# A change to a kernel

A Trainium2 kernel in raw Bass. Each change is traced through the code before it is run; then its result is given, and at the end why.

## The inputs

From the reference program:

~~~python
D_MODEL = 1024
BATCH = 1
SEQ = 1024
DEPTH = 1
DEC_BATCH = 1
DEC_SEQ = 64
PAST_LEN = 1024
CHUNK = 64
WINDOW = 128
WINDOW_CHUNKS = WINDOW // CHUNK
HEAD_DIM = 64
ATTN_HEADS = 8
KV_HEADS = 2
ATTN_GROUP = ATTN_HEADS // KV_HEADS
RET_HEADS = 8
RET_HEAD_DIM = 64
ATTN_WIDTH = ATTN_HEADS * HEAD_DIM
KV_WIDTH = KV_HEADS * HEAD_DIM
RET_WIDTH = RET_HEADS * RET_HEAD_DIM
MIX_WIDTH = ATTN_WIDTH + RET_WIDTH
IN_WIDTH = ATTN_WIDTH + 2 * KV_WIDTH + 4 * RET_WIDTH
PEER_HEADS = 8
PEER_KEYS = 128
PEER_EXPERTS = PEER_KEYS * PEER_KEYS
PEER_QDIM = 256
PEER_HALF = PEER_QDIM // 2
PEER_TOPK = 16
PEER_BLOCK = 128
EPS = 1e-6
NEG_INF = -1e30
kernel_name = "hymba_swa_retention_peer_stream_step"
_drawn_inputs = setup_inputs
def setup_inputs(seed: int = 0) -> dict:
    key = jax.random.key(seed)
    ks = jax.random.split(key, 18)
    f32 = jnp.float32
    nrm = lambda k, shape, scale: jax.random.normal(k, shape, f32) * scale
    return {
        "x_prompt": nrm(ks[0], (BATCH, SEQ, D_MODEL), 1.0),
        "x_sample": nrm(ks[1], (DEC_BATCH, DEC_SEQ, D_MODEL), 1.0),
        "cache_attn_k": nrm(ks[2], (DEPTH, DEC_BATCH, WINDOW, KV_HEADS, HEAD_DIM), 1.0),
        "cache_attn_v": nrm(ks[3], (DEPTH, DEC_BATCH, WINDOW, KV_HEADS, HEAD_DIM), 1.0),
        "state_ret": nrm(ks[4], (DEPTH, DEC_BATCH, RET_HEADS, RET_HEAD_DIM, RET_HEAD_DIM), 1.0),
        "attn_norm_g": 1.0 + nrm(ks[5], (DEPTH, D_MODEL), 0.01),
        "w_in": nrm(ks[6], (DEPTH, D_MODEL, IN_WIDTH), D_MODEL ** -0.5),
        "attn_sinks": nrm(ks[7], (DEPTH, ATTN_HEADS), 0.5),
        "ret_norm_g": 1.0 + nrm(ks[8], (DEPTH, RET_WIDTH), 0.01),
        "w_out": nrm(ks[9], (DEPTH, MIX_WIDTH, D_MODEL), MIX_WIDTH ** -0.5),
        "ffn_norm_g": 1.0 + nrm(ks[10], (DEPTH, D_MODEL), 0.01),
        "peer_w_q": nrm(ks[11], (DEPTH, D_MODEL, PEER_HEADS * PEER_QDIM), D_MODEL ** -0.5),
        "peer_sub_keys": nrm(ks[12], (DEPTH, PEER_HEADS, 2, PEER_KEYS, PEER_HALF), PEER_HALF ** -0.5),
        "peer_u": nrm(ks[13], (DEPTH, PEER_EXPERTS, D_MODEL), D_MODEL ** -0.5),
        "peer_v": nrm(ks[14], (DEPTH, PEER_EXPERTS, D_MODEL), 0.5),
        "final_norm_g": 1.0 + nrm(ks[15], (D_MODEL,), 0.01),
    }
def setup_inputs(seed=0):
    import zlib
    import numpy as np
    out = dict(_drawn_inputs(seed))
    spreads = {}
    factors = {'attn_sinks': 77.236, 'ret_norm_g': 55.908, 'final_norm_g': 187.697, 'ffn_norm_g': 20.294}
    for name, (base, spread) in spreads.items():
        noise = np.random.default_rng([zlib.crc32(name.encode()), seed]).standard_normal(out[name].shape)
        drawn = base * np.exp(spread * noise) if base else spread * noise
        out[name] = __import__('jax').numpy.asarray(drawn.astype(out[name].dtype))
    for name, factor in factors.items():
        out[name] = (out[name] * factor).astype(out[name].dtype)
    return out
~~~

## The kernel

This version passes the check below. Parts that the changes do not touch are left out, as marked.

~~~python
from contextlib import ExitStack
import numpy as np
import concourse.bass as bass
from concourse import mybir
ALU = mybir.AluOpType
ACT = mybir.ActivationFunctionType
F32 = mybir.dt.float32
I32 = mybir.dt.int32
U32 = mybir.dt.uint32
AX_X = mybir.AxisListType.X
P = 128
D = 1024
KC = D // P
CHUNK = 64
WINDOW = 128
HD = 64
HEADS = 8
KVH = 2
RH = 8
AW = HEADS * HD
KVW = KVH * HD
RW = RH * HD
IN_W = AW + 2 * KVW + 4 * RW
C_KA, C_VA = AW, AW + KVW
C_QR = AW + 2 * KVW
C_KR, C_VR, C_GT = C_QR + RW, C_QR + 2 * RW, C_QR + 3 * RW
PH = 8
NKEY = 128
TOPK = 16
HC = 2 * PH
EPS = 1e-6
SLOTS = PH * TOPK
PROMPT_BLOCKS = 8
NBLK = PROMPT_BLOCKS + 1
SAMPLE = PROMPT_BLOCKS
MASKED_DIST = 1e30 * 256
WCOLS = 512
N_IN, N_OUT, N_Q = -(-IN_W // WCOLS), D // WCOLS, 2 * PH * 128 // WCOLS
WRING = 3
EARLY = 4
# ... lines 41 to 43 left out
WTBUF = 2
WORK = 6144
RING = 14
# ... lines 47 to 54 left out
W_PIECES = pieces()
# ... lines 56 to 61 left out
SLOPES = [2.0 ** (-8.0 * (h + 1) / HEADS) for h in range(HEADS)]
# ... lines 63 to 73 left out
PHASES = [
# ... lines 75 to 86 left out
PIECE = 16
# ... lines 88 to 94 left out
class Planner:
# ... lines 96 to 126 left out
    def phase(self, us, vs, split, share):
# ... lines 128 to 131 left out
        begun = self.count
# ... lines 133 to 144 left out
    for blocks, us, vs in PHASES:
# ... lines 146 to 159 left out
class Pace:
    NORM, PIECE, ATTN, PEER = 6, 7.2, 55, 105
    BEGUN_PEER = (58, 103)
    SPARE = 6
    def __init__(self, blocks, items):
        g = len(blocks)
        begun = blocks == PHASES[1][0]
# ... lines 167 to 183 left out
        self.begun = begun
# ... lines 185 to 190 left out
def shape_constants():
# ... lines 192 to 197 left out
    scale = HD ** -0.5
# ... lines 199 to 201 left out
    gin = np.zeros((P, RH // 2, P))
    gout = np.zeros((P, 2, RH))
    gblk = np.zeros((P, 2, RH // 2))
    for h in range(RH):
        g = np.exp(lg[h])
        decay[:, h % 2, h // 2] = np.where(seen, g ** np.abs(i - j), 0.0) * scale
        half = slice(HD * (h % 2), HD * (h % 2) + HD)
# ... lines 209 to 218 left out
def hymba_peer_program(nc, x_prompt, x_sample, cache_attn_k, cache_attn_v, state_ret, attn_norm_g, w_in,
# ... lines 220 to 225 left out
    def w_piece(n):
        name, p, half = W_PIECES[n]
# ... lines 228 to 235 left out
    with ExitStack() as ctx:
# ... lines 237 to 243 left out
        dist, ident, iota16 = cv[0], cv[6], cv[5]
        decay = cv[1].rearrange("p (e a i) -> p e a i", e=2, a=RH // 2)
        gin = cv[2].rearrange("p (a i) -> p a i", i=P)
        gout = cv[3].rearrange("p (s h) -> p s h", s=2)
# ... lines 248 to 251 left out
        g_ret = sb("g_ret", [P, RW])
        sinks = sb("sinks", [P, HEADS])
        wbuf = sb("wbuf", [P, WRING, KC // 2 * WCOLS])
        keysT = sb("keysT", [P, HC, NKEY])
        ring = sb("ring", [P, RING, D])
        x_in = sb("x_in", [P, 2, D])
        h_nat = sb("h_nat", [P, D])
# ... lines 259 to 264 left out
        early = ring[:, 2:5, :].rearrange("p r n -> p (r n)")
        x_of = {0: ring[:, 0, :]}
        act_of = {0: ring[:, 1, :].rearrange("p (k t) -> p k t", t=P)}
        proj_of, pq_of = {0: early[:, 0:IN_W]}, {0: early[:, 0:HC * P]}
        for blocks, _, _ in PHASES[1:]:
            for g, b in enumerate(blocks):
                x_of[b], act_of[b] = x_in[:, g, :], actT[:, g]
                proj_of[b] = wide[:, g * IN_W:(g + 1) * IN_W]
# ... lines 273 to 279 left out
        KW = WINDOW + P
        scores = part(HEADS * KW).rearrange("p (h k) -> p h k", h=HEADS)
        qT = part(AW).rearrange("p (j q) -> p j q", q=P)
        qrT = part(RW).rearrange("p (a q) -> p a q", q=P)
        krT = part(RW).rearrange("p (a q) -> p a q", q=P)
        qrTs = part(RW).rearrange("p (a q) -> p a q", q=P)
        k_dec = part(RW)
        gate_e = part(RW)
        retP = part(RH * P).rearrange("p (e a i) -> p e a i", e=2, a=RH // 2)
        off[0] = HEADS * KW
        probsT = part(HEADS * KW).rearrange("p (h s q) -> p h s q", h=HEADS, s=2)
# ... lines 291 to 296 stand in the diff
        top_f = part(HC * TOPK).rearrange("p (c k) -> p c k", k=TOPK)
        pos_f = part(2 * SLOTS).rearrange("p (s n) -> p s n", s=2)
        half_f = part(2 * SLOTS).rearrange("p (s n) -> p s n", s=2)
        expert_f = part(SLOTS)
        top_v = part(HC * TOPK).rearrange("p (c k) -> p c k", k=TOPK)
        best_v = part(PH * TOPK).rearrange("p (h k) -> p h k", k=TOPK)
        top_i = part(HC * TOPK).bitcast(U32).rearrange("p (c k) -> p c k", k=TOPK)
# ... lines 304 to 309 left out
        cache_kT = sb("cache_kT", [P, WINDOW])
        kT_win = sb("kT_win", [P, WINDOW + P])
        v_prev = sb("v_prev", [P, KVW])
        cache_k = sb("cache_k", [P, KVW])
        cache_v = sb("cache_v", [P, KVW])
        state = sb("state", [P, RH // 2, 2 * HD])
        state_s = sb("state_s", [P, RH // 2, HD])
        state_p = sb("state_p", [P, RH // 2, HD])
        stats = sb("stats", [P, 8, HEADS])
        row_max, neg_max, sink_e, den, rden, r_sum, r_var, r_std = (stats[:, i, :] for i in range(8))
# ... lines 320 to 323 left out
        u_gate = sb("u_gate", [P, UBUF, SLOTS])
        hidden = sb("hidden", [P, SLOTS])
        weight = sb("weight", [P, SLOTS])
        weightT = sb("weightT", [P, WTBUF, P])
        spread = sb("spread", [P, 2 * PIECE * 32 + 31])
        x1_v = sb("x1_v", [P, D])
# ... lines 330 to 335 stand in the diff
        keys_in = sem("keys_in")
        x_landed = [sem(f"x_landed{g}") for g in range(3)]
        w_landed = [sem(f"w_landed{i}") for i in range(WRING)]
        x1_stored = [sem(f"x1_stored{g}") for g in range(3)]
        sample_packed = sem("sample_packed")
        x1_in = sem("x1_in")
# ... lines 342 to 345 left out
        vec_step = sem("vec_step")
        act_step = sem("act_step")
        cleared = sem("cleared")
# ... lines 349 to 351 left out
        kv_carried = sem("kv_carried")
# ... lines 353 to 355 left out
        in_done, proj_ready = sem("in_done"), sem("proj_ready")
        qk_tr, qk_ready = sem("qk_tr"), sem("qk_ready")
        scores_done, scores_read = sem("scores_done"), sem("scores_read")
        max_ready, exp_ready, gate_exp = sem("max_ready"), sem("exp_ready"), sem("gate_exp")
        ret_done, retP_ready = sem("ret_done"), sem("retP_ready")
        or_done, kv_done, or_read = sem("or_done"), sem("kv_done"), sem("or_read")
        state_ready = sem("state_ready")
        var_ready, sd_ready = sem("var_ready"), sem("sd_ready")
        probs_tr, probsT_ready = sem("probs_tr"), sem("probsT_ready")
        ctx_done, mixed_ready = sem("ctx_done"), sem("mixed_ready")
        mix_tr, mixT_ready = sem("mix_tr"), sem("mixT_ready")
# ... lines 367 to 397 left out
        class Chain:
            def __init__(self, eng, own):
                self.eng, self.own, self.count, self.last = eng, own, {}, None
            def put(self, ins, signal=None):
                signal = signal or self.own
                ins.then_inc(signal, 1)
                self.count[signal.name] = self.count.get(signal.name, 0) + 1
                self.last = (signal, self.count[signal.name])
            def settle(self):
                self.eng.wait_ge(*self.last)
# ... lines 408 to 420 left out
        def _(sp):
            def load_piece(blocks, n):
# ... lines 423 to 425 left out
                elif n >= WRING:
                    name, p, half = W_PIECES[n - WRING]
                    if half == 0:
                        firsts = sum(h == 0 for _, _, h in W_PIECES[:n - WRING + 1])
                        grp = next(i for i, phase in enumerate(PHASES) if phase[0] == blocks)
                        sp.wait_ge(half_used, grp * (N_IN - 1 + N_OUT + N_Q) + firsts)
                    elif name == "w_in":
                        sp.wait_ge(in_done, N_IN * b0 + (p + 1) * G)
# ... lines 434 to 458 left out
            def store_window_and_state(b):
                T = rows(b)
                sp.wait_ge(proj_ready, N_IN * NBLK)
                for c, old, dst_p, dst_s in ((C_KA, cache_k, new_k_prompt, new_k_sample),
                                             (C_VA, cache_v, new_v_prompt, new_v_sample)):
                    dst = (dst_s if b == SAMPLE else dst_p)[0, 0].rearrange("t h d -> t (h d)")
                    sp.dma_start(dst[WINDOW - T:WINDOW, :], proj_of[b][0:T, c:c + KVW]).then_inc(side_stored, 16)
                    if b == SAMPLE:
                        sp.wait_ge(cache_in, 64)
                        sp.dma_start(dst[0:WINDOW - T, :], old[T:WINDOW, :]).then_inc(side_stored, 16)
                sp.wait_ge(state_ready, b + 1)
                dst = (new_s_sample if b == SAMPLE else new_s_prompt)[0, 0].rearrange("(a e) d f -> e d a f", e=2)
                for e in range(2):
                    half = slice(HD * e, HD * e + HD)
                    src = state[half, :, half] if b == SAMPLE else state_p[half, :, :]
                    sp.dma_start(dst[e], src).then_inc(side_stored, 16)
            th = Threader(nothing)
            for n_phase, (blocks, _, _) in enumerate(PHASES):
# ... lines 477 to 483 left out
                if b0 == 0:
                    load_x(0)
                    sp.dma_start(const[:], tables).then_inc(consts_in, 16)
                    for t, src in ((g_attn, attn_norm_g[0]), (g_ffn, ffn_norm_g[0]), (g_ret, ret_norm_g[0]),
                                   (sinks, attn_sinks[0]), (g_fin, final_norm_g)):
                        sp.dma_start(t[:], src.partition_broadcast(P)).then_inc(consts_in, 16)
# ... lines 490 to 494 left out
                    for e in range(2):
                        half = slice(HD * e, HD * e + HD)
                        sp.dma_start(state_s[half, :, :], old[e]).then_inc(cache_in, 16)
# ... lines 498 to 524 left out
        def _(pool):
            pool.memset(spread[:], 0.0).then_inc(cleared, 1)
            pool.memset(weight[:], 0.0).then_inc(cleared, 1)
            pool.memset(state[:, :, :], 0.0).then_inc(cleared, 1)
# ... lines 529 to 558 left out
        def _(act):
            ch = Chain(act, act_step)
            copy = nc.scalar.copy
# ... lines 562 to 586 left out
            def spread_out(v, piece):
# ... lines 588 to 592 left out
                else:
                    act.wait_ge(cleared, 3)
                at = n % 2 * PIECE * 32
                dst = spread[:, at:at + PIECE * 32].rearrange("p (r j c) -> p r j c", j=groups, c=32)[:, :, :, 31]
                if v != SAMPLE:
                    src = weightT[:, v % WTBUF, :].rearrange("p (j r) -> p r j", j=groups)[:, piece * runs:(piece + 1) * runs, :]
                    ch.put(copy(dst, src), spread_ready)
                else:
                    for half in (slice(0, 64), slice(64, 128)):
                        src = weightT[half, v % WTBUF, half].rearrange("p (j r) -> p r j", j=groups)
                        src = src[:, piece * runs:(piece + 1) * runs, :]
# ... lines 604 to 611 left out
            def square_sum(b, g, ms, sd, sq):
# ... lines 613 to 615 left out
                ch.put(nc.scalar.activation(junk[0:T, :], x_of[b][0:T, :], ACT.Square,
                                            accum_out=norm_s[0:T, g:g + 1]), sq)
                act.wait_ge(ms, b + 1)
                ch.put(nc.scalar.activation(norm_s[0:T, 4 + g:5 + g], norm_s[0:T, 2 + g:3 + g], ACT.Sqrt), sd)
            def four(bank, T):
                return ps[:, bank, :].rearrange("p (c t) -> p c t", c=4)[:, :, 0:T]
            def squares_1(blocks):
                for g, b in enumerate(blocks):
                    th.step("norm1", g)
                    act.wait_ge(x_landed[place(b)], 16 * len(sharing(b)))
                    if b == 0:
                        act.wait_ge(cleared, 3)
                    square_sum(b, g, ms1_ready, sd1_ready, sq1_ready)
            def h_copied(g, b):
                T = rows(b)
                th.step("norm1", g, 0.5)
                for i in range(2):
                    act.wait_ge(h_tr, 2 * b + i + 1)
                    ch.put(copy(act_of[b][:, 4 * i:4 * i + 4, 0:T], four(i, T)), hT_ready)
            def projected(blocks, chunks):
                G = len(blocks)
                for p in chunks:
                    for g, b in enumerate(blocks):
                        m = p * G + g
                        th.step("w_in", p * G, (G + g + 1) / 2)
                        act.wait_ge(in_done, N_IN * blocks[0] + m + 1)
                        T = rows(b)
                        end = min((p + 1) * WCOLS, IN_W)
                        dst, src = proj_of[b][0:T, p * WCOLS:end], ps[0:T, 2 + m % 2, 0:end - p * WCOLS]
                        if p == 0:
                            for v in range(KVH):
                                heads = proj_of[b][0:T, 0:AW].rearrange("p (j v d) -> p j v d", v=KVH, d=HD)[:, :, v, :]
                                part_v = src[:, v * AW // KVH:(v + 1) * AW // KVH].rearrange("p (j d) -> p j d", d=HD)
                                ch.put(copy(heads, part_v), proj_ready if v else None)
                        else:
                            ch.put(copy(dst, src), proj_ready)
            th = Threader(item)
            for n_phase, (blocks, _, _) in enumerate(PHASES):
                th.phase(n_phase)
                G = len(blocks)
                if not G:
                    th.rest()
                    continue
                b0 = blocks[0]
                begun = blocks == following
                if not begun:
                    squares_1(blocks)
                if b0 == 0:
                    for i in range(4):
                        act.wait_ge(keys_tr, i + 1)
                        ch.put(copy(keysT[:, 4 * i:4 * i + 4, :], four(i, P)), keys_ready)
                    act.wait_ge(cache_tr, 1)
                    ch.put(copy(cache_kT[:], ps[:, 0, 0:P]), keys_ready)
# ... lines 669 to 684 stand in the diff
                    act.wait_ge(qk_tr, 4 * b + 4)
                    ch.put(copy(krT[:, :, 0:T], four(3, T)), qk_ready)
                    ch.put(nc.scalar.activation(gate_e[0:T, :], proj_of[b][0:T, C_GT:C_GT + RW], ACT.Exp, scale=-1.0),
                           gate_exp)
                    th.step("attn", g, 0.25)
                    act.wait_ge(max_ready, b + 1)
                    for h in range(HEADS):
                        ch.put(nc.scalar.activation(scores[0:T, h, lo:hi], scores[0:T, h, lo:hi], ACT.Exp,
                                                    bias=neg_max[0:T, h:h + 1], accum_out=den[0:T, h:h + 1]))
                    ch.put(nc.scalar.activation(sink_e[0:T, :], sink_e[0:T, :], ACT.Exp), exp_ready)
                    th.step("attn", g, 0.55)
                    act.wait_ge(var_ready, b + 1)
# ... lines 697 to 708 stand in the diff
                            ch.put(copy(dst, src), probsT_ready)
                    th.step("attn", g, 0.8)
                    if b < SAMPLE:
                        act.wait_ge(ctx_done, b + 1)
                        ch.settle()
                        cached = b + 1 == SAMPLE
                        if cached:
                            act.wait_ge(cache_in, 64)
                        ch.put(copy(kT_win[:, 0:WINDOW], cache_kT[:] if cached else kT_win[:, WINDOW:WINDOW + T]))
                        ch.put(copy(v_prev[:], cache_v[:] if cached else proj_of[b][:, C_VA:C_VA + KVW]), kv_carried)
                    th.step("attn", g, 0.9)
                    for i in range(2):
                        act.wait_ge(mix_tr, 2 * b + i + 1)
                        ch.put(copy(act_of[b][:, 4 * i:4 * i + 4, 0:T], four(i, T)), mixT_ready)
# ... lines 723 to 726 left out
                for g, b in enumerate(blocks):
                    T = rows(b)
                    th.step("norm2", g, 0.5)
                    for i in range(2):
                        act.wait_ge(h2_tr, 2 * b + i + 1)
                        ch.put(copy(act_of[b][:, 4 * i:4 * i + 4, 0:T], four(i, T)), h2T_ready)
                if b0 == 0:
                    squares_1(following)
                if blocks[-1] == SAMPLE:
                    act.wait_ge(side_stored, 16 * 10)
                def query_copied(b, i, bank):
                    T = rows(b)
                    act.wait_ge(pq_tr, N_Q * b + i + 1)
                    ch.put(copy(pqT[:, 4 * i:4 * i + 4, 0:T], four(bank, T)), pqT_ready)
                def sims_copied(b, i, bank):
                    T = rows(b)
                    act.wait_ge(sims_done, N_Q * b + i + 1)
                    ch.put(copy(sims[0:T, 4 * i:4 * i + 4, :], four(bank, P)[0:T]), sims_ready)
                def weighed(b):
                    act.wait_ge(gdiff_ready, b + 1)
                    bv = best_v[0:rows(b), :, :]
                    ch.put(nc.scalar.activation(bv, bv, ACT.Exp), gexp_ready)
# ... lines 749 to 789 left out
        def _(dve):
# ... lines 791 to 808 left out
            def weights(u):
# ... lines 810 to 812 left out
                dve.wait_ge(cleared, 3)
# ... lines 814 to 824 left out
            def final(v):
# ... lines 826 to 831 left out
                ch.put(v_.tensor_tensor_reduce(out=acc, in0=x1_v[0:T, :], in1=x1_v[0:T, :], scale=1.0,
                                               scalar=0.0, op0=ALU.mult, op1=ALU.add,
                                               accum_out=fin_s[0:T, 0:1]), acc_read)
# ... lines 835 to 841 left out
            def norm(b, g, sq, ms, sd, gain, out, out_sem):
# ... lines 843 to 849 left out
                def last():
                    ch.put(v_.scalar_tensor_tensor(out=out[0:T, :], in0=x_of[b][0:T, :],
                                                   scalar=norm_s[0:T, 6 + g:7 + g], in1=gain[0:T, :],
                                                   op0=ALU.mult, op1=ALU.mult), out_sem)
                return last
            def norm_1(blocks):
                for g, b in enumerate(blocks):
                    th.step("norm1", g)
                    last = norm(b, g, sq1_ready, ms1_ready, sd1_ready, g_attn, h_nat, h_ready)
                    if b:
                        dve.wait_ge(h_tr, 2 * b)
                        dve.wait_ge(mix_tr, 2 * blocks[0])
                    last()
            def per_head(ap, T, n):
                return ap[0:T, :].unsqueeze(2).broadcast_to([T, HEADS, n])
            def top16(values, best, where, T, count, tick, arrival=nothing):
                for half in range(2):
                    out = slice(8 * half, 8 * half + 8)
                    ch.settle()
                    for c in range(count):
                        if half == 0:
# ... lines 871 to 873 left out
                    ch.settle()
# ... lines 875 to 877 left out
                    if half == 0:
                        ch.settle()
# ... lines 880 to 884 left out
            for n_phase, (blocks, _, _) in enumerate(PHASES):
                th.phase(n_phase)
                G = len(blocks)
                if not G:
                    th.rest()
                    continue
                b0 = blocks[0]
                if blocks != following:
                    norm_1(blocks)
                for g, b in enumerate(blocks):
# ... lines 895 to 913 stand in the diff
                    ch.settle()
                    ch.put(v_.tensor_tensor(row_max[0:T, :], row_max[0:T, :], sinks[0:T, :], ALU.max))
# ... lines 916 to 921 stand in the diff
                        src = ps[0:T, e, :].rearrange("p (a i) -> p a i", i=P)[:, :, 0:T]
# ... lines 923 to 929 stand in the diff
                    ch.settle()
                    ch.put(v_.tensor_scalar(r_sum[0:T, :], r_sum[0:T, :], 1.0 / HD, None, ALU.mult))
                    ch.settle()
                    ch.put(v_.tensor_tensor(cen, o_ps, per_head(r_sum, T, HD), ALU.subtract), or_read)
                    ch.settle()
                    ch.put(v_.tensor_tensor(sq, cen, cen, ALU.mult))
                    ch.settle()
                    ch.put(v_.tensor_reduce(r_var[0:T, :], sq, AX_X, ALU.add))
                    ch.settle()
                    ch.put(v_.tensor_scalar(r_var[0:T, :], r_var[0:T, :], 1.0 / HD, EPS, ALU.mult, ALU.add), var_ready)
                    dve.wait_ge(kv_done, b + 1)
                    for e in range(2):
                        half = slice(HD * e, HD * e + HD)
                        ch.put(v_.tensor_tensor(
                            state[half, :, half], state[half, :, half],
                            gblk[half, 1 if b == SAMPLE else 0, :].unsqueeze(2).broadcast_to([HD, RH // 2, HD]),
                            ALU.mult))
                    ch.settle()
# ... lines 948 to 954 stand in the diff
                    if last_prompt:
                        dve.wait_ge(cache_in, 64)
                        ch.settle()
                        for e in range(2):
                            half = slice(HD * e, HD * e + HD)
                            ch.put(v_.tensor_copy(state[half, :, half], state_s[half, :, :]),
                                   state_ready if e else None)
                    th.step("attn", g, 0.7)
                    dve.wait_ge(gate_exp, b + 1)
                    ch.put(v_.tensor_scalar(gate_e[0:T, :], gate_e[0:T, :], 1.0, None, ALU.add))
                    ch.settle()
                    ch.put(v_.reciprocal(gate_e[0:T, :], gate_e[0:T, :]))
                    ch.settle()
                    ch.put(v_.tensor_tensor(gate_e[0:T, :], gate_e[0:T, :], proj_of[b][0:T, C_GT:C_GT + RW], ALU.mult))
                    dve.wait_ge(sd_ready, b + 1)
                    ch.put(v_.reciprocal(r_std[0:T, :], r_std[0:T, :]))
                    ch.settle()
                    ch.put(v_.tensor_tensor(gate_e[0:T, :], gate_e[0:T, :], g_ret[0:T, :], ALU.mult))
                    ch.put(v_.tensor_tensor(cen, cen, per_head(r_std, T, HD), ALU.mult))
                    ch.settle()
                    dve.wait_ge(h_tr, 2 * (b0 + G))
                    if g:
                        dve.wait_ge(mix_tr, 2 * b)
                    ch.put(v_.tensor_tensor(h_nat[0:T, AW:AW + RW], centred[0:T, :], gate_e[0:T, :], ALU.mult))
                    dve.wait_ge(exp_ready, b + 1)
                    ch.put(v_.tensor_tensor(den[0:T, :], den[0:T, :], sink_e[0:T, :], ALU.add))
                    ch.settle()
                    ch.put(v_.reciprocal(rden[0:T, :], den[0:T, :]))
                    ch.settle()
# ... lines 984 to 990 stand in the diff
                        m = p * G + g
                        th.step("w_out", p * G, (G + g + 1) / 2)
                        T = rows(b)
                        dve.wait_ge(out_done, N_OUT * b0 + m + 1)
                        x = x_of[b][0:T, p * WCOLS:(p + 1) * WCOLS]
                        ch.put(v_.tensor_tensor(x, x, ps[0:T, 2 + m % 2, 0:WCOLS], ALU.add), x1_ready)
# ... lines 997 to 1005 left out
                for g, b in enumerate(blocks):
# ... lines 1007 to 1016 left out
                    def experts_turned(b):
# ... lines 1018 to 1020 left out
                        ch.put(v_.tensor_copy(v_idx[:, b % VBUF, 0:rows(b)], ps[:, 0, 0:rows(b)]), expertT_ready)
# ... lines 1022 to 1024 left out
                    for h0, h1 in ((0, PH // 2), (PH // 2, PH)) if b == 0 else ((0, PH),):
# ... lines 1026 to 1028 left out
                        ch.settle()
# ... lines 1030 to 1086 left out
        def _(pe):
            def item(kind, b, k):
                if kind == "v" and k % QUAD == QUAD - 1:
                    quad(b, k // QUAD)
                elif kind == "weights":
                    pe.wait_ge(weight_ready, b + 1)
                    pe.transpose(ps[:, B_UX, 0:P], weight[:], ident).then_inc(weight_tr, 1)
            def quad(v, q):
# ... lines 1095 to 1100 left out
                for c in range(2):
                    for i, (t, tile) in enumerate(zip(tokens, tiles)):
                        j = 32 * (t // 32)
                        at = 32 * ((QUAD * q + i) % (2 * PIECE)) + 31 - t % 32
                        mm = pe.matmul(ps[j:j + 32, B_ACC + c, :], spread[:, at:at + 32],
                                       tile[:, 512 * c:512 * c + 512], start=(t % 32 == 0),
                                       stop=(t % 32 == 31), skip_group_check=True)
                mm.then_inc(summed, 1)
            def transposed(bank, T, src, count, signal, width=P):
                for c in range(count):
                    mm = pe.transpose(ps[0:width, bank, c * P:c * P + T], src(c), ident[0:T, 0:T])
                mm.then_inc(signal, 1)
# ... lines 1113 to 1121 left out
            def project(blocks, grp, chunks):
                G = len(blocks)
                def free(g, b, m):
                    pe.wait_ge(hT_ready, 2 * b + 2)
                    if m >= 2:
                        pe.wait_ge(proj_ready, N_IN * blocks[0] + m - 1)
                for p in chunks:
                    products(grp, "w_in", p, blocks, free, in_done)
            def products(grp, name, p, blocks, free, signal):
                G = len(blocks)
                parts = halves(name, p)
                for i, (n, half) in enumerate(parts):
                    last = i == len(parts) - 1
                    for g, b in enumerate(blocks):
# ... lines 1136 to 1139 left out
                        pe.wait_ge(w_landed[n % WRING],
                                   16 * (grp * len(range(n % WRING, PIECES, WRING)) + n // WRING + 1))
                        w = w_place(n)
                        ks = range(KC) if half is None else range(half * (KC // 2), (half + 1) * (KC // 2))
                        for k in ks:
                            if k == ks[len(ks) // 2]:
                                th.step(name, p * G, (i * G + g + 0.5) / len(parts))
                            mm = pe.matmul(ps[0:T, 2 + m % 2, 0:w.shape[-1]], act_of[b][:, k, 0:T], w[:, k - ks[0], :],
                                           start=(k == 0), stop=(k == KC - 1), skip_group_check=True)
                        if last:
                            mm.then_inc(signal, 1)
                        elif g == G - 1:
                            mm.then_inc(half_used, 1)
            th = Threader(item)
            pe.wait_ge(consts_in, 16 * 6)
            grp = 0
            for n_phase, (blocks, _, _) in enumerate(PHASES):
                th.phase(n_phase)
                G = len(blocks)
                if not G:
                    th.rest()
                    continue
# ... lines 1162 to 1166 left out
                    pe.wait_ge(cache_in, 64)
                    pe.wait_ge(keys_ready, 1)
                    transposed(0, P, lambda c: cache_k[:], 1, cache_tr)
                    pe.wait_ge(keys_ready, 5)
                begun = blocks == following
                if b0:
                    pe.wait_ge(expertT_ready, b0)
# ... lines 1174 to 1183 stand in the diff
                    if g:
                        pe.wait_ge(mixT_ready, 2 * b)
                    transposed(0, T, lambda c: pr[0:T, c * P:(c + 1) * P], 4, qk_tr)
                    transposed(1, T, lambda c: pr[0:T, C_KA:C_KA + KVW], 1, qk_tr)
                    transposed(2, T, lambda c: pr[0:T, C_QR + c * P:C_QR + (c + 1) * P], 4, qk_tr)
# ... lines 1189 to 1196 stand in the diff
                        mm = pe.matmul(ps[0:T, h // 2, c + lo:c + hi], qT[half, h % 4, 0:T], kT_win[half, lo:hi],
                                       start=True, stop=True)
                        if h % 2:
                            mm.then_inc(scores_done, 1)
                    th.step("attn", g, 0.3)
                    for e in range(2):
                        pe.wait_ge(scores_read, 4 * b + e + 1)
                        half = slice(HD * e, HD * e + HD)
                        for a in range(RH // 2):
                            mm = pe.matmul(ps[0:T, e, a * P:a * P + T], krT[half, a, 0:T], qrT[half, a, 0:T],
                                           start=True, stop=True)
                        mm.then_inc(ret_done, 1)
# ... lines 1209 to 1218 stand in the diff
                        for e in range(2):
                            h = 2 * a + e
                            mm = pe.matmul(ps[0:T, 2, h * HD:(h + 1) * HD], retP[0:T, e, a, 0:T],
                                           pr[0:T, C_VR + h * HD:C_VR + (h + 1) * HD], start=False, stop=(e == 1),
                                           skip_group_check=True)
                    mm.then_inc(or_done, 1)
                    for a in range(RH // 2):
                        mm = pe.matmul(ps[:, 3, a * P:(a + 1) * P], k_dec[0:T, a * P:(a + 1) * P],
                                       pr[0:T, C_VR + a * P:C_VR + (a + 1) * P], start=True, stop=True)
                    mm.then_inc(kv_done, 1)
                    th.step("attn", g, 0.6)
                    pe.wait_ge(exp_ready, b + 1)
                    for i in range(4):
                        if i == 2:
                            pe.wait_ge(or_read, b + 1)
                        if i == 3:
                            pe.wait_ge(state_ready, b + 1)
# ... lines 1236 to 1258 stand in the diff
                    for i in range(2):
                        transposed(i, T, lambda c: h_nat[0:T, (4 * i + c) * P:(4 * i + c + 1) * P], 4, mix_tr)
                def out_free(g, b, m):
                    pe.wait_ge(mixT_ready, 2 * b + 2)
                    if m >= 2:
                        pe.wait_ge(x1_ready, N_OUT * b0 + m - 1)
                for p in range(N_OUT):
                    products(grp, "w_out", p, blocks, out_free, out_done)
                for g, b in enumerate(blocks):
# ... lines 1268 to 1270 left out
                    pe.wait_ge(mixT_ready, 2 * (b0 + G))
# ... lines 1272 to 1283 left out
                def similarities(b, i, bank):
                    for c in range(4 * i, 4 * i + 4):
                        mm = pe.matmul(ps[0:rows(b), bank, (c % 4) * P:(c % 4 + 1) * P], pqT[:, c, 0:rows(b)],
                                       keysT[:, c, :], start=True, stop=True)
                    mm.then_inc(sims_done, 1)
# ... lines 1289 to 1297 left out
                for p in range(N_Q):
                    products(grp, "w_q", p, blocks, q_free, q_done)
# ... lines 1300 to 1361 left out
~~~

## The check

Each version is built for the chip and then run in the instruction-level simulator with its race detector on. The run must end, and the outputs must be finite and agree with the reference within bounds. A version can fail by a data race, a semaphore race, a deadlock, NaN or inf, wrong values, a read of memory that it has not written, or a refusal by the build. The simulator fills memory that was never written with NaN and refuses most reads of bytes that still belong to an earlier tile.

## Change 1, to the kernel above

~~~diff
--- before.py
+++ after.py
@@ -291,6 +291,7 @@
         off[0] += 2 * RW
         centred = part(RW)
         squares = part(RW)
+        probsT_0 = ring[:, 8, :].rearrange("p (h q) -> p h q", h=HEADS)
         off[0] = 0
         pqT = part(HC * P).rearrange("p (c t) -> p c t", t=P)
         sims = part(HC * NKEY).rearrange("p (c n) -> p c n", n=NKEY)
@@ -330,6 +331,7 @@
         fin_s = sb("fin_s", [P, 4])
         ps = ctx.enter_context(nc.psum_tensor("ps", [P, 8, 512], F32))
         B_UX, B_ACC = 4, 6
+        B0_SCORES, B0_A, B0_B = 4, 6, 7
         ux_ps = ps[:, B_UX:B_UX + 2, :].rearrange("p a n -> p (a n)")
         consts_in = sem("consts_in")
         cache_in = sem("cache_in")
@@ -669,16 +671,52 @@
                 if not begun:
                     for g, b in enumerate(blocks):
                         h_copied(g, b)
-                projected(blocks, range(EARLY if begun else 0, N_IN))
+                if b0 == 0:
+                    projected(blocks, range(2))
+                    act.wait_ge(qk_tr, 1)
+                    ch.put(nc.scalar.mul(qT[:, :, :], four(B0_A, P), HD ** -0.5), qk_ready)
+                    act.wait_ge(qk_tr, 2)
+                    ch.put(copy(kT_win[:, WINDOW:WINDOW + P], ps[:, B0_B, 0:P]), qk_ready)
+                    projected(blocks, range(2, 4))
+                    act.wait_ge(qk_tr, 3)
+                    ch.put(copy(qrT[:, :, :], four(B0_A, P)), qk_ready)
+                    act.wait_ge(qk_tr, 4)
+                    ch.put(copy(krT[:, :, :], four(B0_B, P)), qk_ready)
+                    act.wait_ge(max_ready, 1)
+                    for h in range(HEADS):
+                        own = scores[:, h, WINDOW:WINDOW + P]
+                        ch.put(nc.scalar.activation(own, own, ACT.Exp, bias=neg_max[:, h:h + 1],
+                                                    accum_out=den[:, h:h + 1]))
+                    ch.put(nc.scalar.activation(sink_e[:, :], sink_e[:, :], ACT.Exp), exp_ready)
+                    projected(blocks, range(4, 5))
+                    for i in range(2):
+                        act.wait_ge(probs_tr, i + 1)
+                        ch.put(copy(probsT_0[:, 4 * i:4 * i + 4, :], four(B0_SCORES + i, P)), probsT_ready)
+                    projected(blocks, range(5, N_IN))
+                    ch.settle()
+                    ch.put(nc.scalar.activation(gate_e[:, :], proj_of[0][:, C_GT:C_GT + RW], ACT.Exp, scale=-1.0),
+                           gate_exp)
+                    act.wait_ge(var_ready, 1)
+                    ch.put(nc.scalar.activation(r_std[:, :], r_var[:, :], ACT.Sqrt), sd_ready)
+                    act.wait_ge(ctx_done, 1)
+                    ch.settle()
+                    ch.put(copy(kT_win[:, 0:WINDOW], kT_win[:, WINDOW:WINDOW + P]))
+                    ch.put(copy(v_prev[:], proj_of[0][:, C_VA:C_VA + KVW]), kv_carried)
+                    for i in range(2):
+                        act.wait_ge(mix_tr, i + 1)
+                        ch.put(copy(act_of[0][:, 4 * i:4 * i + 4, :], four(i, P)), mixT_ready)
+                else:
+                    projected(blocks, range(EARLY if begun else 0, N_IN))
                 for g, b in enumerate(blocks):
+                    if b == 0:
+                        continue
                     T = rows(b)
-                    lo, hi = (WINDOW if b == 0 else 0), WINDOW + T
+                    lo, hi = 0, WINDOW + T
                     th.step("attn", g, 0.05)
                     act.wait_ge(qk_tr, 4 * b + 1)
                     ch.put(nc.scalar.mul(qT[:, :, 0:T], four(0, T), HD ** -0.5), qk_ready)
                     act.wait_ge(qk_tr, 4 * b + 2)
-                    if b:
-                        ch.settle()
+                    ch.settle()
                     ch.put(copy(kT_win[:, WINDOW:WINDOW + T], ps[:, 1, 0:T]), qk_ready)
                     act.wait_ge(qk_tr, 4 * b + 3)
                     ch.put(copy(qrT[:, :, 0:T], four(2, T)), qk_ready)
@@ -697,12 +735,10 @@
                     ch.put(nc.scalar.activation(r_std[0:T, :], r_var[0:T, :], ACT.Sqrt), sd_ready)
                     th.step("attn", g, 0.65)
                     for i in range(4):
-                        act.wait_ge(probs_tr, 4 * b + i + 1)
+                        act.wait_ge(probs_tr, 4 * b + i - 1)
                         src = ps[:, i, :].rearrange("p (h s q) -> p h s q", h=2, s=2)
                         dst = probsT[:, 2 * i:2 * i + 2, :, :]
-                        if b == 0:
-                            ch.put(copy(dst[:, :, 1, :], src[:, :, 1, :]), probsT_ready)
-                        elif b == SAMPLE:
+                        if b == SAMPLE:
                             ch.put(copy(dst[:, :, 0, 0:T], src[:, :, 0, 0:T]))
                             ch.put(copy(dst[0:T, :, 1, 0:T], src[0:T, :, 1, 0:T]), probsT_ready)
                         else:
@@ -895,19 +931,24 @@
                     T = rows(b)
                     lo, hi = (WINDOW if b == 0 else 0), WINDOW + T
                     th.step("attn", g, 0.1)
-                    dve.wait_ge(proj_ready, N_IN * b0 + (N_IN - 1) * G + g + 1)
-                    ch.put(v_.tensor_tensor(k_dec[0:T, :].rearrange("p (h d) -> p h d", h=RH),
-                                            proj_of[b][0:T, C_KR:C_KR + RW].rearrange("p (h d) -> p h d", h=RH),
-                                            per_head(gout[:, 1 if b == SAMPLE else 0, :], T, HD), ALU.mult))
-                    dve.wait_ge(qk_ready, 4 * b + 4)
-                    ch.put(v_.tensor_tensor(qrTs[:, :, 0:T], qrT[:, :, 0:T], gin[:, :, 0:T], ALU.mult))
+                    def key_sides():
+                        dve.wait_ge(proj_ready, 4 if b == 0 else N_IN * b0 + (N_IN - 1) * G + g + 1)
+                        ch.put(v_.tensor_tensor(k_dec[0:T, :].rearrange("p (h d) -> p h d", h=RH),
+                                                proj_of[b][0:T, C_KR:C_KR + RW].rearrange("p (h d) -> p h d", h=RH),
+                                                per_head(gout[:, 1 if b == SAMPLE else 0, :], T, HD), ALU.mult))
+                        dve.wait_ge(qk_ready, 4 * b + 4)
+                        ch.put(v_.tensor_tensor(qrTs[:, :, 0:T], qrT[:, :, 0:T], gin[:, :, 0:T], ALU.mult))
+                    if b:
+                        key_sides()
                     th.step("attn", g, 0.2)
                     for h in range(HEADS):
                         if h % 2 == 0:
-                            dve.wait_ge(scores_done, 4 * b + h // 2 + 1)
+                            dve.wait_ge(scores_done, 4 * b + h // 2 + 1 if b else 2 * (h // 4) + 2)
                         c = (h % 2) * KW
+                        src = (ps[0:T, h // 2, c:c + hi] if b else
+                               ps[:, B0_SCORES + h // 4, (h % 4) * P:(h % 4 + 1) * P])
                         ch.put(v_.scalar_tensor_tensor(out=scores[0:T, h, lo:hi], in0=dist[0:T, lo:hi],
-                                                       scalar=-SLOPES[h], in1=ps[0:T, h // 2, c + lo:c + hi],
+                                                       scalar=-SLOPES[h], in1=src,
                                                        op0=ALU.mult, op1=ALU.add), scores_read if h % 2 else None)
                     ch.settle()
                     ch.put(v_.tensor_reduce(row_max[0:T, :], scores[0:T, :, lo:hi], AX_X, ALU.max))
@@ -916,6 +957,8 @@
                     ch.settle()
                     ch.put(v_.tensor_tensor(sink_e[0:T, :], sinks[0:T, :], row_max[0:T, :], ALU.subtract))
                     ch.put(v_.tensor_scalar(neg_max[0:T, :], row_max[0:T, :], -1.0, None, ALU.mult), max_ready)
+                    if b == 0:
+                        key_sides()
                     th.step("attn", g, 0.35)
                     for e in range(2):
                         dve.wait_ge(ret_done, 2 * b + e + 1)
@@ -923,7 +966,7 @@
                         ch.put(v_.tensor_tensor(retP[0:T, e, :, 0:T], src, decay[0:T, e, :, 0:T], ALU.mult), retP_ready)
                     th.step("attn", g, 0.5)
                     dve.wait_ge(or_done, b + 1)
-                    o_ps = ps[0:T, 2, :].rearrange("p (h d) -> p h d", h=RH)
+                    o_ps = ps[0:T, 2 if b else B0_A, :].rearrange("p (h d) -> p h d", h=RH)
                     cen = centred[0:T, :].rearrange("p (h d) -> p h d", h=RH)
                     sq = squares[0:T, :].rearrange("p (h d) -> p h d", h=RH)
                     ch.put(v_.tensor_reduce(r_sum[0:T, :], o_ps, AX_X, ALU.add))
@@ -948,7 +991,7 @@
                     last_prompt = b + 1 == SAMPLE
                     for e in range(2):
                         half = slice(HD * e, HD * e + HD)
-                        kv = ps[half, 3, :].rearrange("p (a f) -> p a f", a=RH // 2)[:, :, half]
+                        kv = ps[half, 3 if b else B0_B, :].rearrange("p (a f) -> p a f", a=RH // 2)[:, :, half]
                         dst = state_p[half, :, :] if last_prompt else state[half, :, half]
                         ch.put(v_.tensor_tensor(dst, state[half, :, half], kv, ALU.add),
                                state_ready if e and not last_prompt else None)
@@ -984,7 +1027,7 @@
                     th.step("attn", g, 0.85)
                     dve.wait_ge(ctx_done, b + 1)
                     ch.put(v_.tensor_tensor(h_nat[0:T, 0:AW].rearrange("p (h d) -> p h d", h=HEADS),
-                                            ps[0:T, 3, :].rearrange("p (h d) -> p h d", h=HEADS),
+                                            ps[0:T, 3 if b else B0_SCORES, :].rearrange("p (h d) -> p h d", h=HEADS),
                                             per_head(rden, T, HD), ALU.mult), mixed_ready)
                 for p in range(N_OUT):
                     for g, b in enumerate(blocks):
@@ -1174,10 +1217,74 @@
                 if not begun:
                     for g, b in enumerate(blocks):
                         h_transposed(g, b, sims_ready, 4 * b0)
-                project(blocks, grp, range(EARLY if begun else 0, N_IN))
+                if b0 == 0:
+                    pr = proj_of[0]
+                    project(blocks, grp, range(2))
+                    pe.wait_ge(proj_ready, 1)
+                    transposed(B0_A, P, lambda c: pr[:, c * P:(c + 1) * P], 4, qk_tr)
+                    pe.wait_ge(proj_ready, 2)
+                    transposed(B0_B, P, lambda c: pr[:, C_KA:C_KA + KVW], 1, qk_tr)
+                    project(blocks, grp, range(2, 3))
+                    pe.wait_ge(qk_ready, 2)
+                    for h in range(HEADS):
+                        half = slice(HD * (h // 4), HD * (h // 4) + HD)
+                        mm = pe.matmul(ps[:, B0_SCORES + h // 4, (h % 4) * P:(h % 4 + 1) * P], qT[half, h % 4, :],
+                                       kT_win[half, WINDOW:WINDOW + P], start=True, stop=True)
+                        if h % 2:
+                            mm.then_inc(scores_done, 1)
+                    project(blocks, grp, range(3, 4))
+                    pe.wait_ge(proj_ready, 3)
+                    transposed(B0_A, P, lambda c: pr[:, C_QR + c * P:C_QR + (c + 1) * P], 4, qk_tr)
+                    pe.wait_ge(proj_ready, 4)
+                    transposed(B0_B, P, lambda c: pr[:, C_KR + c * P:C_KR + (c + 1) * P], 4, qk_tr)
+                    project(blocks, grp, range(4, 5))
+                    pe.wait_ge(qk_ready, 4)
+                    for e in range(2):
+                        half = slice(HD * e, HD * e + HD)
+                        for a in range(RH // 2):
+                            mm = pe.matmul(ps[:, e, a * P:(a + 1) * P], krT[half, a, :], qrT[half, a, :],
+                                           start=True, stop=True)
+                        mm.then_inc(ret_done, 1)
+                    pe.wait_ge(scores_read, 4)
+                    pe.wait_ge(exp_ready, 1)
+                    for i in range(2):
+                        for h in range(4 * i, 4 * i + 4):
+                            mm = pe.transpose(ps[:, B0_SCORES + i, (h % 4) * P:(h % 4 + 1) * P],
+                                              scores[:, h, WINDOW:WINDOW + P], ident)
+                        mm.then_inc(probs_tr, 1)
+                    project(blocks, grp, range(5, N_IN))
+                    pe.wait_ge(proj_ready, 5)
+                    pe.wait_ge(retP_ready, 2)
+                    pe.wait_ge(cleared, 3)
+                    for a in range(RH // 2):
+                        pe.matmul(ps[:, B0_A, a * P:(a + 1) * P], qrTs[:, a, :], state[:, a, :],
+                                  start=True, stop=False, skip_group_check=True)
+                        for e in range(2):
+                            h = 2 * a + e
+                            mm = pe.matmul(ps[:, B0_A, h * HD:(h + 1) * HD], retP[:, e, a, :],
+                                           pr[:, C_VR + h * HD:C_VR + (h + 1) * HD], start=False, stop=(e == 1),
+                                           skip_group_check=True)
+                    mm.then_inc(or_done, 1)
+                    for a in range(RH // 2):
+                        mm = pe.matmul(ps[:, B0_B, a * P:(a + 1) * P], k_dec[:, a * P:(a + 1) * P],
+                                       pr[:, C_VR + a * P:C_VR + (a + 1) * P], start=True, stop=True)
+                    mm.then_inc(kv_done, 1)
+                    pe.wait_ge(probsT_ready, 2)
+                    for h in range(HEADS):
+                        v0 = HD * (h // 4)
+                        mm = pe.matmul(ps[:, B0_SCORES, h * HD:(h + 1) * HD], probsT_0[:, h, :],
+                                       pr[:, C_VA + v0:C_VA + v0 + HD], start=True, stop=True)
+                    mm.then_inc(ctx_done, 1)
+                    pe.wait_ge(mixed_ready, 1)
+                    for i in range(2):
+                        transposed(i, P, lambda c: h_nat[:, (4 * i + c) * P:(4 * i + c + 1) * P], 4, mix_tr)
+                else:
+                    project(blocks, grp, range(EARLY if begun else 0, N_IN))
                 for g, b in enumerate(blocks):
+                    if b == 0:
+                        continue
                     T = rows(b)
-                    lo, hi = (WINDOW if b == 0 else 0), WINDOW + T
+                    lo, hi = 0, WINDOW + T
                     pr = proj_of[b]
                     th.step("attn", g)
                     pe.wait_ge(proj_ready, N_IN * (b0 + G))
@@ -1189,8 +1296,7 @@
                     transposed(3, T, lambda c: pr[0:T, C_KR + c * P:C_KR + (c + 1) * P], 4, qk_tr)
                     th.step("attn", g, 0.15)
                     pe.wait_ge(qk_ready, 4 * b + 4)
-                    if b:
-                        pe.wait_ge(kv_carried, b)
+                    pe.wait_ge(kv_carried, b)
                     for h in range(HEADS):
                         half = slice(HD * (h // 4), HD * (h // 4) + HD)
                         c = (h % 2) * KW
@@ -1209,10 +1315,7 @@
                     th.step("attn", g, 0.45)
                     pe.wait_ge(scores_read, 4 * b + 4)
                     pe.wait_ge(retP_ready, 2 * b + 2)
-                    if b:
-                        pe.wait_ge(state_ready, b)
-                    else:
-                        pe.wait_ge(cleared, 3)
+                    pe.wait_ge(state_ready, b)
                     for a in range(RH // 2):
                         pe.matmul(ps[0:T, 2, a * P:(a + 1) * P], qrTs[:, a, 0:T], state[:, a, :],
                                   start=True, stop=False, skip_group_check=True)
@@ -1236,23 +1339,19 @@
                         for h in (2 * i, 2 * i + 1):
                             for s in range(2):
                                 keys = T if s else WINDOW
-                                if b == 0 and s == 0:
-                                    continue
                                 c = (2 * (h % 2) + s) * P
                                 mm = pe.transpose(ps[0:keys, i, c:c + T], scores[0:T, h, s * WINDOW:s * WINDOW + keys],
                                                   ident[0:T, 0:T])
                         mm.then_inc(probs_tr, 1)
                     th.step("attn", g, 0.75)
-                    pe.wait_ge(probsT_ready, 4 * b + 4)
-                    if b:
-                        pe.wait_ge(mixed_ready, b)
+                    pe.wait_ge(probsT_ready, 4 * b + 2)
+                    pe.wait_ge(mixed_ready, b)
                     for h in range(HEADS):
                         v0 = HD * (h // 4)
                         out = ps[0:T, 3, h * HD:(h + 1) * HD]
-                        if b:
-                            pe.matmul(out, probsT[:, h, 0, 0:T], v_prev[:, v0:v0 + HD], start=True, stop=False)
+                        pe.matmul(out, probsT[:, h, 0, 0:T], v_prev[:, v0:v0 + HD], start=True, stop=False)
                         mm = pe.matmul(out, probsT[0:T, h, 1, 0:T], pr[0:T, C_VA + v0:C_VA + v0 + HD],
-                                       start=(b == 0), stop=True)
+                                       start=False, stop=True)
                     mm.then_inc(ctx_done, 1)
                     th.step("attn", g, 0.9)
                     pe.wait_ge(mixed_ready, b + 1)
~~~

### Trace

1. Hunks in order.
 - Buffers: new view `probsT_0` = `ring[:, 8, :]`, 8 x 128 columns.
 - Banks: new names `B0_SCORES` = 4 (and 5), `B0_A` = 6, `B0_B` = 7.
 - ScalarE: block 0 gets its own interleaved sequence. The general loop skips b = 0, and the `probs_tr` wait becomes `4 * b + i - 1`.
 - VectorE: `key_sides()` moves after `max_ready` for b = 0. Sources for b = 0 move to banks 4/5, 6, 7 and 4.
 - TensorE: block 0 is interleaved with `project`. The general loop skips b = 0, its `if b` branches are flattened, and the `probsT_ready` wait becomes `4 * b + 2`.

2. Constants. IN_W = 512 + 256 + 2048 = 2816, so N_IN = 6.
 - Column starts: Q 0, KA 512, VA 640, QR 768, KR 1280, VR 1792, GT 2304.
 - Pieces: p0 0–512, p1 –1024, p2 –1536, p3 –2048, p4 –2560, p5 –2816.
 - Required `proj_ready`: Q 1, KA 2, QR 3, KR 4, VR 5, GT 6. TensorE waits 1, 2, 3, 4, then 5 before reading VR. `key_sides` waits 4 for KR. All match. The counts presume block 0 alone in its group; `begun`, `proj_of` and `early` holding one IN_W fit that.

3. Can the three queues deadlock?
 - TensorE: p0, p1 (m < 2, no `proj_ready` wait); `proj_ready` 1, Q transposes; `proj_ready` 2, KA transpose; p2 (waits `proj_ready` 1); `qk_ready` 2; scores; p3 (`proj_ready` 2); QR and KR; p4 (`proj_ready` 3); `qk_ready` 4; ret; `scores_read` 4 and `exp_ready` 1; probs; p5 (`proj_ready` 4).
 - ScalarE: copies p0, p1; `qk_tr` 1, 2; copies p2, p3; `qk_tr` 3, 4; `max_ready` 1; exps; copies p4; `probs_tr` 1, 2; copies p5.
 - VectorE needs only `scores_done` for `max_ready`, which TensorE issues before p3. ScalarE holds back p4's copy until after the exps, but TensorE needs only `proj_ready` 4 for p5, and that is p3's copy. `key_sides` needs `qk_ready` 4, issued before ScalarE's `max_ready` wait.
 - Had `key_sides` stayed before the scores, it would only have been later, not circular. No cycle.
 - Tail: `or_done` and `kv_done` need `retP_ready` 2. ScalarE's `var_ready` comes from VectorE after `or_done`. `ctx_done` needs `probsT_ready` 2, already given. `mixed_ready` follows `ctx_done`, `gate_exp` and `sd_ready`. No cycle there either.

4. Banks 6 and 7. The Q and KA results are read with `qk_ready` 1 and 2; TensorE waits 2 before the QR and KR overwrite. Those are read with `qk_ready` 3 and 4; it waits 4 before the `or` and `kv` products. VectorE's reads of banks 6 and 7 precede `mixed_ready` on its queue, and TensorE waits for `mixed_ready` 1 before anything later could use these banks. Closed by `pe.wait_ge(mixed_ready, 1)`.

5. Banks 4 and 5. `scores_done` rises at h = 1, 3, 5, 7. VectorE waits `2 * (h // 4) + 2`: 2 for h = 0, 2 and 4 for h = 4, 6. So it reads bank 4 only after h = 3 has finished, with TensorE by then in bank 5. The Trainium skill's PSUM page says two engines in one bank and quadrant collide, whatever the columns; the whole-bank wait avoids that. Probs overwrite these banks after `scores_read` 4. The context product overwrites bank 4 after `probsT_ready` 2.
 Heads 0–3 use row half 0 and bank 4, heads 4–7 row half 64 and bank 5, so different row tiles do not share a bank here.

6. Banks 0–3. Ret products write banks 0 and 1; their last ScalarE readers are the key, cache and h copies, covered by `keys_ready` 5 and `hT_ready` 2. Mix transposes reuse 0 and 1 after `retP_ready` 2. Projection keeps 2 and 3 with its own `m - 1` waits. Does w_out hit bank 3 while p5's copy reads it? `out_free` waits `mixT_ready` 2, issued by ScalarE after that copy. Ordered.

7. Moved `key_sides`: k_dec and qrTs are followed by retP with no `settle`. Does TensorE see qrTs finished? The old order had settles on `vec_step` in between; the new one leaves TensorE relying on `retP_ready`, signalled by a later VectorE instruction. VectorE's queue is strict FIFO, and its page says the next op does not start until the previous one's pipe empties, except that one that is not held starts earlier. That page also warns that this is no visibility fence for a same-engine read without a semaphore. retP reads neither k_dec nor qrTs, so no such read occurs. The cross-engine pattern is also what the sample branch's two probs copies with one `probsT_ready` rely on. The remaining doubt is small.

8. `probsT_0` in ring slot 8. Who else holds those bytes early? Printed users are x (slot 0), act (1) and `early` (2–4). Writes come from ScalarE after `probs_tr`, reads by TensorE after `probsT_ready` 2, all 1024 columns by two copies of 4 heads. If the raw keys lie there, their transposes have finished before `keys_ready` 5. Expert rows need indices that come from block 0 after its mix. The placing lines for other early loads are left out; nothing printed conflicts.
 Why not `probsT`? It starts at `HEADS * KW` = 2048, over qT, qrT, krT and qrTs, and qrTs is still to be read. The separate view avoids that overlap.

9. Semaphore totals. Block 0 now gives `probs_tr` 2 and `probsT_ready` 2 instead of 4. For b = 1 ScalarE waits 4 + i - 1 = 3..6, TensorE 6; at b = 8 it waits 31..34 and 34 = 2 + 8·4. Correct. The others keep their totals: `qk_tr` 4, `qk_ready` 4, `scores_done` 4, `scores_read` 4, `ret_done` 2, `mix_tr` 2, `kv_carried` 1.

10. Same-engine reads on ScalarE. `gate_e` reads GT from p4 and p5; `ch.settle()` waits `proj_ready` 6, which counts both. The kT_win carry reads the copy behind `qk_ready` 2, which TensorE awaited before `ctx_done` 1, and ScalarE waits for that. v_prev likewise through `proj_ready`. The mixT copies overwrite `act_of[0]` after `mix_tr`, behind all projections on the TensorE queue.

11. Values.
 - Scores columns 128–256 are written, reduced, exponentiated and transposed; the lower half is never read for b = 0. For b ≥ 1, `lo` = 0 and the source `c:c + hi` has the same width.
 - `or` accumulation in bank 6: each a starts a group with `start=True`, and two heads add onto it before the next a clears the bank's bits; completed columns keep their data.
 - For b ≥ 1 the context product's `start=False` second matmul matches the old `b == 0` false case.
 - State is zero by `cleared` 3 before its first use.
 - Operands: full-partition fp32 views, no GpSimd on PSUM.

12. Weighing. No certain fault appears. The riskiest new accesses are the reuse of banks 4–7, closed by `qk_ready` 4, `scores_read` 4 and `mixed_ready` 1, and ring slot 8, whose early loads are only partly printed. Forecast: the version passes.

Verdict before the run: it passes the check (chance of passing: 86 in 100).

### Result

The version passed the check. It also gave the right result on a Trainium2 chip.

## Why change 1 passed

A near version failed with a data race:

~~~text
PsumBankConflict: PSUM bank conflict (core 0): DVE READ(ps) and the earlier PE WRITE(ps) both use PSUM bank 4, partitions 0-31, and nothing orders them: the earlier instruction is PE instruction #58 and engine DVE is only synchronized with PE instructions through #56.
Prior Instruction I-15045 :  PE Matmult out=[dt.float32@ps_set+2432:[[4096, 128], [1, 128]]] in=[dt.float32@kT_win_set+128:[[256, 64], [1, 128]], dt.float32@work_set+2432:[[6144, 64], [1, 128]]] start_tensor_calc=True stop_tensor_calc=True tile_size=(64, 128) tile_position=(0, 0)  update:S[scores_done]++1
[cut]
~~~

From that version to this one:

~~~diff
--- before.py
+++ after.py
@@ -944,5 +944,5 @@
                     for h in range(HEADS):
                         if h % 2 == 0:
-                            dve.wait_ge(scores_done, 4 * b + h // 2 + 1)
+                            dve.wait_ge(scores_done, 4 * b + h // 2 + 1 if b else 2 * (h // 4) + 2)
                         c = (h % 2) * KW
                         src = (ps[0:T, h // 2, c:c + hi] if b else
~~~

The easiest place to break is block 0's packing of four score heads into one PSUM bank. The new products write `ps[:, B0_SCORES + h // 4, ...]`, so heads 0–3 share bank 4 and heads 4–7 share bank 5, while `scores_done` still rises after every second head.

The near version waited `4 * b + h // 2 + 1`. For b = 0 and h = 0 that is 1, reached after head 1. VectorE could then read bank 4 while TensorE wrote heads 2 and 3 there. The message names bank 4, partitions 0–31. Its output offset 2432 is 2048 + 3·128, which is head 3. VectorE was synchronized through PE #56 only, and the write was #58.

This version waits `2 * (h // 4) + 2`: 2 for h = 0 and 2, and 4 for h = 4 and 6. Each read begins only after the last product into its bank. The general blocks put two heads in each bank (`h // 2`), so the one-pair count protects them.

The deciding rule is in both the message and the Trainium skill's PSUM page: two engines may not access one bank and quadrant at once, even at different columns. On a chip the page reports an error and mostly wrong read data. No chip run of the near version is shown.

The trace in hindsight. Step 5 decided it: it counted the waits 2 and 4 and gave the whole-bank rule, which is what the near version's race confirms.

Step 11 is false in "full-partition fp32 views". The score operands `qT[half, h % 4, :]` and `kT_win[half, WINDOW:WINDOW + P]` cover 64 partitions, as do `krT[half, a, :]` and `qrT[half, a, :]`. The message shows 64 as well. This does not alter the finding.

Step 8 rested partly on left-out lines about ring slot 8. The pass shows no conflict there in this run. The doubt kept in step 7 about the moved `key_sides` also raised no race. Step 12 named other waits as closing banks 4–7 and omitted `scores_done`, though step 5 had it.

To carry over. When matmul outputs are repacked so that more of them share a PSUM bank, recount each reader's semaphore wait against the last write into that whole bank, not against the columns it reads.
